# A change to a kernel

A Trainium2 kernel in raw Bass. Each change is traced through the code before it is run; then its result is given, and at the end why.

## The inputs

From the reference program:

~~~python
D_MODEL = 1024
BATCH = 1
SEQ = 256
DEPTH = 2
HEAD_DIM = 64
CHUNK = 64
Q_BLOCK = 128
N_HEADS_A = 8
N_HEADS_B = 8
N_HEADS_C = 8
N_HEADS_D = 8
N_KV_D = 2
LEFT_CHUNKS_C = 8
REL_CLIP = 128
WINDOW_D = 128
WINDOW_CHUNKS_D = WINDOW_D // CHUNK
D_FF = 2816
D_PLE = 256
EPS = 1e-6
NEG = -1e30
A_W = N_HEADS_A * HEAD_DIM
B_W = N_HEADS_B * HEAD_DIM
C_W = N_HEADS_C * HEAD_DIM
D_W = N_HEADS_D * HEAD_DIM
KV_W = N_KV_D * HEAD_DIM
MIX_EVEN = A_W + B_W
MIX_ODD = C_W + D_W
IN_EVEN = 3 * A_W + N_HEADS_A + 3 * B_W
IN_ODD = 3 * C_W + D_W + 2 * KV_W
kernel_name = 'hybrid_streaming_fox_sb_chunk_swa'
_drawn_inputs = setup_inputs
def setup_inputs(seed: int = 0) -> dict:
    key = jax.random.key(seed)
    ks = jax.random.split(key, 24)
    f32 = jnp.float32
    ne = (DEPTH + 1) // 2
    no = DEPTH // 2
    def w(k, shape, fan_in):
        return jax.random.normal(k, shape, f32) * fan_in ** -0.5
    def gain(k, shape):
        return 1.0 + 0.01 * jax.random.normal(k, shape, f32)
    return {
        'x': jax.random.normal(ks[0], (BATCH, SEQ, D_MODEL), f32),
        'p': jax.random.normal(ks[1], (DEPTH, BATCH, SEQ, D_PLE), f32),
        'ln_ffn1': gain(ks[2], (DEPTH, D_MODEL)),
        'w_ffn1_gu': w(ks[3], (DEPTH, D_MODEL, 2 * D_FF), D_MODEL),
        'w_ffn1_down': w(ks[4], (DEPTH, D_FF, D_MODEL), D_FF),
        'ln_mix': gain(ks[5], (DEPTH, D_MODEL)),
        'w_in_even': w(ks[6], (ne, D_MODEL, IN_EVEN), D_MODEL),
        'b_forget': 1.0 + 5.0 * jax.random.uniform(ks[7], (ne, N_HEADS_A), f32),
        'w_out_even': w(ks[8], (ne, MIX_EVEN, D_MODEL), MIX_EVEN),
        'w_in_odd': w(ks[9], (no, D_MODEL, IN_ODD), D_MODEL),
        'rel_bias': 0.1 * jax.random.normal(ks[10], (no, N_HEADS_C, 2 * REL_CLIP + 1), f32),
        'sinks': 0.5 * jax.random.normal(ks[11], (no, N_HEADS_D), f32),
        'w_out_odd': w(ks[12], (no, MIX_ODD, D_MODEL), MIX_ODD),
        'ln_ffn2': gain(ks[13], (DEPTH, D_MODEL)),
        'w_ffn2_gu': w(ks[14], (DEPTH, D_MODEL, 2 * D_FF), D_MODEL),
        'w_ffn2_down': w(ks[15], (DEPTH, D_FF, D_MODEL), D_FF),
        'ln_ple': gain(ks[16], (DEPTH, D_MODEL)),
        'w_ple_gate': w(ks[17], (DEPTH, D_MODEL, D_MODEL), D_MODEL),
        'w_ple_proj': w(ks[18], (DEPTH, D_PLE, D_MODEL), D_PLE),
        'ln_final': gain(ks[19], (D_MODEL,)),
    }
def setup_inputs(seed=0):
    import zlib
    import numpy as np
    out = dict(_drawn_inputs(seed))
    spreads = {}
    factors = {'ln_ffn1': 8.0,
     'ln_mix': 8.0,
     'rel_bias': 31.774,
     'sinks': 7.806,
     'ln_ffn2': 8.0,
     'ln_ple': 64.0,
     'ln_final': 32.215}
    for name, (base, spread) in spreads.items():
        noise = np.random.default_rng([zlib.crc32(name.encode()), seed]).standard_normal(out[name].shape)
        drawn = base * np.exp(spread * noise) if base else spread * noise
        out[name] = __import__('jax').numpy.asarray(drawn.astype(out[name].dtype))
    for name, factor in factors.items():
        out[name] = (out[name] * factor).astype(out[name].dtype)
    return out
~~~

## The kernel

This version passes the check below. Parts that the changes do not touch are left out, as marked.

~~~python
from contextlib import ExitStack
import concourse.bass as bass
from concourse import mybir
ALU = mybir.AluOpType
ACT = mybir.ActivationFunctionType
AX_X = mybir.AxisListType.X
F32 = mybir.dt.float32
F32R = mybir.dt.float32r
BF16 = mybir.dt.bfloat16
I32 = mybir.dt.int32
P = 128
D_MODEL, SEQ, D_FF, D_PLE, DEPTH = 1024, 256, 2816, 256, 2
HD = 64
HEADS = 8
GROUP_W = HEADS * HD
CHUNK = 64
REL_CLIP = 128
KD = D_MODEL // P
KF = D_FF // P
KPLE = D_PLE // P
TOK = SEQ // P
EPS = 1e-6
BIG = 1e30
RING = 4
CH = KD * 256
CH_DOWN = (KF // 2) * P
LOGITS = 3 * P
MAGIC = 0x5F3759DF
NO_SIGN = 0x7FFFFFFF
SCALE = HD ** -0.5
class Phase:
    def __init__(self, kind, layer, which, c0, chunks, units):
        self.kind, self.layer, self.which, self.c0, self.chunks = kind, layer, which, c0, chunks
# ... lines 34 to 36 left out
    for layer in range(DEPTH):
        for kind, which, chunks, unit in (
            ("gu", 0, 2 * KF // 2, CH // 2), ("down", 0, 2 * KD, CH_DOWN // 2),
            ("in", 0, 12 if layer == 0 else 9, CH // 2), ("out", 0, 4, CH // 2),
            ("gu", 1, 2 * KF // 2, CH // 2), ("down", 1, 2 * KD, CH_DOWN // 2),
            ("proj", 0, 1, CH // 2), ("gate", 0, 4, CH // 2),
        ):
# ... lines 44 to 46 left out
def in_tiles(layer):
    tiles = []
    chunk = 0
    for group in range(2):
        neg = not (layer == 0 and group == 1)
        scale = -SCALE if neg else SCALE
# ... lines 53 to 62 left out
        for what in "qkv":
            for j in range(2):
                for n in range(2):
                    if what == "v":
                        tiles.append((chunk, 0, "v", (group, j, n), 1.0))
                    else:
                        tiles.append((chunk, n * P, what, 4 * group + 2 * j + n, scale if what == "q" else 1.0))
                chunk += 1
    return tiles
PLE_TILES = [("p", m) for m in range(KD)] + [("g", m) for m in range(KD)]
# ... lines 73 to 79 stand in the diff
            T += KD
        elif ph.kind == "in":
            tiles = in_tiles(ph.layer)
            ends += [T + sum(t[0] <= r for t in tiles) for r in range(ph.chunks)]
            T += len(tiles)
        elif ph.kind == "out":
            ends += [T + KD + 2 * r + 2 for r in range(ph.chunks)]
            T += 2 * KD
# ... lines 88 to 96 left out
def trunk(nc, x, p, ln_ffn1, w_ffn1_gu, w_ffn1_down, ln_mix, w_in_even, b_forget, w_out_even, w_in_odd,
# ... lines 98 to 101 left out
    for ph in phases:
# ... lines 103 to 109 left out
    with ExitStack() as ctx:
        def sb(name, shape, dt):
            return ctx.enter_context(nc.sbuf_tensor(name, shape, dt))
        def sem(name):
            return ctx.enter_context(nc.semaphore(name))
        xT = sb("xT", [P, KD, SEQ], F32)
        xsA = sb("xsA", [P, KD, 2, SEQ], F32R)
        raw = sb("raw", [P, RING, CH], F32)
        wsp = sb("wsp", [P, RING, 2, CH], F32R)
        with ExitStack() as region:
            osp = region.enter_context(nc.sbuf_tensor("osp", [P, KD, 2, SEQ], F32R))
            qT = region.enter_context(nc.sbuf_tensor("qT", [P, 8, SEQ], F32))
            kT = region.enter_context(nc.sbuf_tensor("kT", [P, 8, SEQ], F32))
            vN = region.enter_context(nc.sbuf_tensor("vN", [P, TOK, 2 * GROUP_W], F32))
        with ExitStack() as region:
            hankel = region.enter_context(nc.sbuf_tensor("hankel", [P, HEADS, 257], F32))
        with ExitStack() as region:
            xin = region.enter_context(nc.sbuf_tensor("xin", [P, TOK, D_MODEL], F32))
            gin = region.enter_context(nc.sbuf_tensor("gin", [P, P], F32))
            proj = region.enter_context(nc.sbuf_tensor("proj", [P, KD, SEQ], F32))
            yT = region.enter_context(nc.sbuf_tensor("yT", [P, KD, SEQ], F32))
            yN = region.enter_context(nc.sbuf_tensor("yN", [P, TOK, D_MODEL], F32))
# ... lines 132 to 135 left out
        with ExitStack() as region:
            pin = region.enter_context(nc.sbuf_tensor("pin", [P, TOK, D_PLE], F32))
            region.enter_context(nc.sbuf_tensor("pin_pad", [P, 6 * 2 * SEQ - TOK * D_PLE], F32))
            psp = region.enter_context(nc.sbuf_tensor("psp", [P, KPLE, 2, SEQ], F32R))
        bias = sb("bias", [P, HEADS, LOGITS], F32)
        probs = sb("probs", [P, 2, LOGITS], F32)
# ... lines 142 to 148 stand in the diff
        ident = sb("ident", [P, P], F32)
        cumtri = sb("cumtri", [P, 2 * P], F32)
        negtri = sb("negtri", [P, P], F32)
        negones = sb("negones", [P, P], F32)
        gains = sb("gains", [P, (4 * DEPTH + 1) * KD], F32)
        gate_n = sb("gate_n", [P, 2, SEQ], F32)
        silu = sb("silu", [P, SEQ], F32)
        hidden = sb("hidden", [P, SEQ], F32)
        tile_s = sb("tile_s", [P, SEQ], F32)
# ... lines 158 to 163 stand in the diff
        nhalf = sb("nhalf", [P, 2], F32)
        rcol = sb("rcol", [P, 2], F32)
        rtmp = sb("rtmp", [P, 2], F32)
        wf_raw = sb("wf_raw", [P, KD, HEADS], F32)
        wf = sb("wf", [P, 2, KD, HEADS], F32R)
        bf = sb("bf", [P, HEADS], F32)
        nsink = sb("nsink", [P, HEADS], F32)
        fl = sb("fl", [P, TOK, HEADS], F32)
# ... lines 172 to 178 left out
        ps = ctx.enter_context(nc.psum_tensor("ps", [P, 8, 512], F32))
        BANK_S, BANK_PT, BANK_F = 4, 6, 7
        BANK_O = (3, 7)
        BANK_COL, BANK_ROW = 7, 6
        landed = [sem(f"landed{s}") for s in range(RING)]
        hi = sem("hi")
# ... lines 185 to 190 stand in the diff
        gains_t, gains_ready = sem("gains_t"), sem("gains_ready")
        gu_cross, gu_sum, gu_norm = sem("gu_cross"), sem("gu_sum"), sem("gu_norm")
        gu_silu, gu_prod, gu_hi, gu_lo = sem("gu_silu"), sem("gu_prod"), sem("gu_hi"), sem("gu_lo")
        resid, xs_hi, xs_lo = sem("resid"), sem("xs_hi"), sem("xs_lo")
        sq_ready, sq_added = sem("sq_ready"), sem("sq_added")
        col_done, row_done = sem("col_done"), sem("row_done")
        nstep, rcol_ready, rdiag_ready, rstd_ready = sem("nstep"), sem("rcol_ready"), sem("rdiag_ready"), sem("rstd_ready")
        qk_ready, v_ready = sem("qk_ready"), sem("v_ready")
        f_biased = sem("f_biased")
# ... lines 200 to 206 stand in the diff
        exp_done, pt_done, pt_ready = sem("exp_done"), sem("pt_done"), sem("pt_ready")
        sb_abs, sb_e, sb_log, sb_sp, incl_done, sb_a = sem("sb_abs"), sem("sb_e"), sem("sb_log"), sem("sb_sp"), sem("incl_done"), sem("sb_a")
        norm_step, probs_ready, pv_done = sem("norm_step"), sem("probs_ready"), sem("pv_done")
        os_hi, os_lo = sem("os_hi"), sem("os_lo")
# ... lines 211 to 218 stand in the diff
            col = (norm % 4) * DEPTH * KD + (norm // 4) * KD + m if norm < 4 * DEPTH else 4 * DEPTH * KD + m
            return gains[:, col:col + 1]
        def stream(norm):
            return xsB if norm == 4 else xsA
        heads = [(layer, group, h) for layer in range(DEPTH) for group in range(2) for h in range(HEADS)]
# ... lines 224 to 226 left out
        def head_q(g):
            _, group, h = heads[g]
# ... lines 229 to 242 left out
        def in_units(ph, n):
            tiles = IN_TILES[ph.layer]
            ends = n + 1 == len(tiles) or tiles[n + 1][0] > tiles[n][0]
# ... lines 246 to 263 left out
        def weight_source(ph, r):
            i = ph.layer
            if ph.kind == "gu":
                w = (w_ffn1_gu, w_ffn2_gu)[ph.which]
                pair, up = r
                return w[i].rearrange("(k p) n -> p k n", p=P)[:, :, bass.ds(pair * 256 + up * D_FF, 256)]
            if ph.kind == "down":
                w = (w_ffn1_down, w_ffn2_down)[ph.which]
                m, half = r
                return w[i].rearrange("(k p) n -> p k n", p=P)[:, half * (KF // 2):(half + 1) * (KF // 2), bass.ds(m * P, P)]
            if ph.kind == "in":
                w = (w_in_even, w_in_odd)[i]
                if i == 1 and r >= 6:
                    r = (8, 6, 7)[r - 6]
                col = r * 256 + (HEADS if i == 0 and r >= 6 else 0)
                return w[0].rearrange("(k p) n -> p k n", p=P)[:, :, col:col + 256]
            if ph.kind == "out":
                w = (w_out_even, w_out_odd)[i]
                return w[0].rearrange("(k p) n -> p k n", p=P)[:, :, r * 256:(r + 1) * 256]
            if ph.kind == "gate":
                return w_ple_gate[i].rearrange("(k p) n -> p k n", p=P)[:, :, r * 256:(r + 1) * 256]
            return w_ple_proj[i].rearrange("(k p) n -> p k n", p=P)
        block = ctx.enter_context(nc.Block())
        @block.sync
        def _(sp):
            def load(ph, r, c, lap=0):
                if not (isinstance(lap, int) and c < RING):
# ... lines 291 to 304 stand in the diff
                    for r in range(RING):
                        load(ph, (r // 2, r % 2), c0 + r)
                    with sp.Fori(0, (ph.chunks - RING - 2) // RING) as i:
                        for r in range(RING):
                            load(ph, (2 * i + (r + RING) // 2, r % 2), c0 + RING + r, lap=i)
# ... lines 310 to 319 left out
            for half, written in enumerate((y_low, y_high)):
                for t in range(TOK):
                    sp.wait_ge(written, t + 1)
                    sl = slice(512 * half, 512 * (half + 1))
                    sp.dma_start(out_rows[:, t, sl], yN[:, t, sl]).then_inc(stored, 16)
            sp.wait_ge(stored, 2 * 16 * TOK)
        @block.gpsimd
        def _(pool):
            made = [0]
            def const(ins):
                made[0] += 1
                ins.then_inc(consts, 1)
            def settle():
                pool.wait_ge(consts, made[0])
            const(pool.memset(ident[:], 0.0))
            settle()
            diag = dict(compare_op=ALU.not_equal, base=0, pattern=[[-1, P]], channel_multiplier=1)
            const(pool.affine_select(out=ident[:], in_=ident[:], fill=1.0, **diag))
            const(pool.memset(identb[:], 0.0))
            const(pool.memset(cumtri[:], 1.0))
            const(pool.memset(negtri[:], -1.0))
# ... lines 341 to 347 stand in the diff
                                     base=0, pattern=[[1, P]], channel_multiplier=-1))
            const(pool.affine_select(out=negtri[:], in_=negtri[:], fill=0.0, compare_op=ALU.is_ge,
                                     base=0, pattern=[[-1, P]], channel_multiplier=1))
            const(pool.affine_select(out=mask_sb[:], in_=mask_sb[:], fill=-BIG, compare_op=ALU.is_gt,
                                     base=0, pattern=[[1, P]], channel_multiplier=-1))
# ... lines 353 to 360 stand in the diff
                            allow_small_or_imprecise_dtypes=True))
            const(pool.memset(rel_sb[:], 0.0))
            const(pool.memset(sqsum[:], 0.0))
# ... lines 364 to 393 stand in the diff
                if h >= 2:
                    pool.wait_ge(logits_ready, 2 * (soft_no[g - 2] + 1))
                pool.tensor_scalar(bias_swa[:, h % 2], dist_swa[:], 2.0 ** -(h + 1), None, ALU.mult).then_inc(swa_bias, 1)
            for norm in range(6, 9):
                squares(norm)
        @block.scalar
        def _(act):
            ptr = [0]
# ... lines 402 to 409 stand in the diff
                               ACT.Copy).then_inc(hi, 1)
            def phase_of(u):
                return [ph for ph in phases if ph.c0 <= u // 2][-1]
            def advance(to):
                while ptr[0] < min(to, 2 * n_chunks):
                    split_unit(ptr[0], phase_of(ptr[0]))
                    ptr[0] += 1
            state = {"T": 0}
            def hidden_step(F, T, b, f, units):
                act.wait_ge(tile_done, T)
                act.activation(cross[:], ps[:, b:b + 3:2, SEQ:], ACT.Copy).then_inc(gu_cross, 1)
# ... lines 421 to 425 left out
                act.activation(hff[:, f, 0, :], hidden[:], ACT.Copy).then_inc(gu_hi, 1)
            def gate_up(ph):
# ... lines 428 to 448 left out
                state["T"] += 2 * KF
            def next_tile():
                state["T"] += 1
                act.wait_ge(tile_done, state["T"])
            def new_stream(norm, m):
                R = KD * norm + m
# ... lines 455 to 476 stand in the diff
            act.activation(wf[:, 0], wf_raw[:], ACT.Copy).then_inc(wf_hi, 1)
            act.wait_ge(rel_ext, 1)
            act.dma_start(rel_scratch.ap(), rel_sb[:]).then_inc(rel_out, 16)
            advance(2 * RING)
            def down(ph, norm):
                for m in range(KD):
                    state["T"] += 1
                    new_stream(norm, m)
                    if m < KD - 1:
                        advance(2 * (ph.c0 + 2 * m + 6))
            def mixer_in(ph, norm):
                if ph.layer == 1:
                    act.wait_ge(tile_done, state["T"])
                    src = bass.AP(rel_scratch, 0, [[1, P], [3 * P, HEADS], [1, 257]])
                    act.dma_start(hankel[:], src).then_inc(rel_back, 16)
                for n, (chunk, col, what, idx, scale) in enumerate(IN_TILES[ph.layer]):
                    next_tile()
                    if is_v(what):
# ... lines 495 to 500 left out
                        act.activation(vN[:, t, start:start + w], ps[:, in_bank(n), 0:w], ACT.Copy,
                                       scale=rcol[:, t:t + 1]).then_inc(v_ready, 1)
                    if not slots(ph.layer, n):
                        advance(in_units(ph, n))
                    if ph.layer == 1 and (what, idx) == ("vd", 0):
# ... lines 506 to 511 stand in the diff
                        act.activation(fa[:], fa[:], ACT.Exp, scale=-1.0).then_inc(f_act, 1)
                        act.wait_ge(f_act, 1)
                        act.activation(fa[:], fa[:], ACT.Ln, bias=1.0).then_inc(f_act, 1)
                    for i in slots(ph.layer, n):
                        attention_step(ph.layer, i)
                        advance(in_units(ph, n))
            def attention_step(layer, i):
                first, n = 2 * HEADS * layer, 2 * HEADS
                g = first + i
                if i < n:
                    s, b = g % 2, soft_no[g]
                    if not is_sb[g]:
                        for t in range(TOK):
                            act.wait_ge(logits_ready, 2 * b + t + 1)
                            sl = slice(0, P) if t == 0 else slice(P, LOGITS)
                            act.activation(probs[:, s, sl], probs[:, s, sl], ACT.Exp, bias=negmax[:, s, t:t + 1],
                                           scale=-1.0, accum_out=rowsum[:, g % 4, t:t + 1]).then_inc(exp_done, 1)
                        if g >= 3 * HEADS:
                            h = heads[g][2]
                            for t in range(TOK):
                                act.activation(sinkexp[:, g % 4, t:t + 1], nsink[:, h:h + 1], ACT.Exp,
                                               bias=negmax[:, s, t:t + 1], scale=-1.0).then_inc(exp_done, 1)
                    else:
                        k = stick_no[g]
                        act.wait_ge(sb_abs, k + 1)
                        act.activation(probs[:, s], probs[:, s], ACT.Exp, scale=-1.0).then_inc(sb_e, 1)
                        act.wait_ge(sb_e, k + 1)
                        act.activation(probs[:, s], probs[:, s], ACT.Ln, bias=1.0).then_inc(sb_log, 1)
                if 1 <= i <= n and not is_sb[g - 1]:
                    b = soft_no[g - 1]
                    act.wait_ge(pt_done, b + 1)
                    if g - 1 >= 2:
                        act.wait_ge(pv_done, g - 2)
                    act.activation(probsT[:, (g - 1) % 2], ps[:, BANK_PT, 0:LOGITS], ACT.Copy).then_inc(pt_ready, 1)
                if 1 <= i <= n and is_sb[g - 1]:
                    k = stick_no[g - 1]
                    act.wait_ge(incl_done, k + 1)
                    if g - 1 >= 2:
                        act.wait_ge(pv_done, g - 2)
                    act.activation(probsT[:, (g - 1) % 2], ps[:, BANK_S + (g - 1) % 2, 0:LOGITS], ACT.Exp).then_inc(sb_a, 1)
                if 3 <= i and (g - 3) % 2 == 1:
                    pair = (g - 3) // 2
                    act.wait_ge(pv_done, 2 * pair + 2)
                    act.activation(osp[:, pair % KD, 0, :], ps[:, BANK_O[pair % 2], 0:SEQ], ACT.Copy).then_inc(os_hi, 1)
            def mixer_out(ph, norm):
# ... lines 557 to 561 left out
                act.wait_ge(pv_done, 2 * HEADS * (ph.layer + 1))
# ... lines 563 to 604 left out
        def _(dve):
            ptr = [0]
            def split_unit(u, ph, lap=0):
                c, half = u // 2, u % 2
# ... lines 609 to 614 left out
            def advance(to):
                while ptr[0] < min(to, 2 * n_chunks):
                    split_unit(ptr[0], phase_of(ptr[0]))
                    ptr[0] += 1
            state = {"T": 0, "n": 0, "o": 0, "h": 0}
            def hidden_step(F, T, b, f, units):
                dve.wait_ge(tile_done, T)
                dve.wait_ge(gu_cross, F + 1)
                dve.tensor_tensor(cross[:], ps[:, b:b + 3:2, 0:SEQ], cross[:], ALU.add).then_inc(gu_sum, 1)
                dve.wait_ge(gu_sum, F + 1 + GU_START)
                dve.tensor_tensor(gate_n[:], cross[:], rstd[:].unsqueeze(1).broadcast_to([P, 2, SEQ]),
                                  ALU.mult).then_inc(gu_norm, 1)
# ... lines 627 to 629 left out
                dve.tensor_tensor(hidden[:], silu[:], gate_n[:, 1], ALU.mult).then_inc(gu_prod, 1)
# ... lines 631 to 633 left out
                dve.tensor_tensor(hff[:, f, 1, :], hidden[:], hff[:, f, 0, :].bitcast(F32), ALU.subtract).then_inc(gu_lo, 1)
# ... lines 635 to 655 left out
            def next_tile():
                state["T"] += 1
                dve.wait_ge(tile_done, state["T"])
            def low_part(norm, m):
                R = KD * norm + m
                if norm == 8:
                    return
                dve.wait_ge(xs_hi, R + 1)
                xs = stream(norm)
                dve.wait_ge(resid, R + 1)
                dve.scalar_tensor_tensor(xs[:, m, 1, :], xT[:, m], gain(norm, m), xs[:, m, 0, :].bitcast(F32),
                                         ALU.mult, ALU.subtract).then_inc(xs_lo, 1)
            def inverse_root(norm):
                def step(ins):
# ... lines 670 to 677 stand in the diff
                for _ in range(2):
                    step(dve.tensor_tensor(rtmp[:], rcol[:], rcol[:], ALU.mult))
                    step(dve.tensor_tensor(rtmp[:], rtmp[:], nhalf[:], ALU.mult))
                    step(dve.scalar_tensor_tensor(rcol[:], rtmp[:], 1.5, rcol[:], ALU.add, ALU.mult))
                step(dve.tensor_tensor(rtmp[:], rcol[:], rcol[:], ALU.mult))
                step(dve.tensor_tensor(rtmp[:], rtmp[:], nhalf[:], ALU.mult))
                last = dve.scalar_tensor_tensor(rcol[:], rtmp[:], 1.5, rcol[:], ALU.add, ALU.mult)
# ... lines 685 to 688 left out
                for t in range(TOK):
                    dve.tensor_scalar(rdiag[:, t], ident[:], rcol[:, t:t + 1], None, ALU.mult).then_inc(rdiag_ready, 1)
                dve.wait_ge(row_done, norm + 1)
                dve.tensor_scalar(rstd[:], ps[:, BANK_ROW, 0:SEQ], -1.0, None, ALU.mult).then_inc(rstd_ready, 1)
                dve.wait_ge(rstd_ready, norm + 1)
            dve.memset(rtmp[:], 0.0).then_inc(gu_sum, GU_START)
# ... lines 695 to 710 stand in the diff
            dve.tensor_scalar(nsink[:], nsink[:], -1.0, None, ALU.mult).then_inc(f_step, 1)
            dve.wait_ge(wf_hi, 1)
            dve.tensor_tensor(wf[:, 1], wf_raw[:], wf[:, 0].bitcast(F32), ALU.subtract).then_inc(wf_lo, 1)
# ... lines 714 to 719 stand in the diff
                    state["h"] += 1
                    dve.wait_ge(tile_half, state["h"])
                    dve.scalar_tensor_tensor(xT[:, m], ps[:, m % 2, SEQ:], 0.5, tile_s[:], ALU.mult, ALU.add).then_inc(resid, 1)
                    if m < KD - 1:
                        advance(ptr[0] + 1)
                    low_part(norm, m)
                    if m < KD - 1:
                        advance(2 * (ph.c0 + 2 * m + 6))
            def forget_gate():
# ... lines 729 to 740 left out
                dve.scalar_tensor_tensor(logf[:], fl[:], 0.0, fa[:], ALU.min, ALU.subtract).then_inc(f_step, 1)
            def mixer_in(ph, norm):
                for n, (chunk, col, what, idx, scale) in enumerate(IN_TILES[ph.layer]):
# ... lines 744 to 747 left out
                    if not is_v(what):
                        dst = (qT if what == "q" else kT)[:, idx, :]
                        dve.scalar_tensor_tensor(dst, ps[:, bank, 0:SEQ], scale, rstd[:], ALU.mult, ALU.mult).then_inc(qk_ready, 1)
# ... lines 751 to 754 left out
                    if ph.layer == 0 and n == 3:
                        dve.wait_ge(fcum_done, 1)
                        dve.tensor_copy(fcum[:], ps[:, BANK_F, 0:TOK * HEADS].rearrange("p (t h) -> p t h", t=TOK)).then_inc(f_step, 1)
                        dve.wait_ge(f_step, 4)
                    if ph.layer == 0 and 4 <= n < 4 + HEADS:
# ... lines 760 to 762 left out
                        dve.scalar_tensor_tensor(bias[:, h, 0:P], fk[:, 0:P], fcum[:, 0, h:h + 1], mask_causal[:, 0:P],
                                                 ALU.subtract, ALU.add)
                        dve.scalar_tensor_tensor(bias[:, h, P:], fk, fcum[:, 1, h:h + 1], mask_causal[:, P:],
                                                 ALU.subtract, ALU.add).then_inc(bias_ready, 1)
                    for i in slots(ph.layer, n):
                        attention_step(ph.layer, i, in_units(ph, n - 1))
# ... lines 769 to 775 stand in the diff
                    _, group, h = heads[g]
                    dve.wait_ge(scores_done, g + 1)
                    S = ps[:, BANK_S + s, 0:LOGITS]
                    if g >= 2:
                        if is_sb[g - 2]:
# ... lines 781 to 797 left out
                if i < n and not is_sb[g]:
                    def step(ins):
                        state["o"] += 1
                        ins.then_inc(norm_step, 1)
                        dve.wait_ge(norm_step, state["o"])
# ... lines 803 to 812 left out
                if i < n and is_sb[g]:
                    dve.wait_ge(sb_log, stick_no[g] + 1)
                    dve.scalar_tensor_tensor(probs[:, s], S, 0.0, probs[:, s], ALU.max, ALU.add).then_inc(sb_sp, 1)
                if 3 <= i and (g - 3) % 2 == 1:
                    pair = (g - 3) // 2
                    dve.wait_ge(os_hi, pair + 1)
                    dve.tensor_tensor(osp[:, pair % KD, 1, :], ps[:, BANK_O[pair % 2], 0:SEQ], osp[:, pair % KD, 0, :].bitcast(F32),
                                      ALU.subtract).then_inc(os_lo, 1)
            def mixer_out(ph, norm):
                for m in range(KD):
# ... lines 823 to 825 left out
                    dve.tensor_tensor(xT[:, m], ps[:, out_bank(ph.layer, m), 0:SEQ], xT[:, m], ALU.add).then_inc(half_resid, 1)
# ... lines 827 to 879 left out
            for t in range(TOK):
                dve.wait_ge(y_turned, t + 1)
                dve.tensor_scalar(yN[:, t, 0:512], ps[:, 4 + t, :], rcol[:, t:t + 1], None, ALU.mult).then_inc(y_low, 1)
        @block.tensor
        def _(pe):
            reader = {}
            def reuse(bank):
                if bank in reader:
                    pe.wait_ge(*reader[bank])
# ... lines 889 to 902 left out
            def chunk_w(slot, k, col, width=256):
                base = k * width + col
                return wsp[:, slot, 0, base:base + P], wsp[:, slot, 1, base:base + P]
            def tile8(bank, slot, col, xs, xs_base=None, sem_=None, form=product):
                for k in range(KD):
                    ready = (sem_, xs_base + k + 1) if xs_base is not None else None
                    mm = form(bank, chunk_w(slot, k, col), xs[:, k], k == 0, k == KD - 1, ready)
# ... lines 910 to 916 stand in the diff
                    mm = pe.matmul(ps[:, BANK_COL, t:t + 1], sqsum[:, t * P:(t + 1) * P], cumtri[:, 2 * P - 1:2 * P],
                                   start=True, stop=True)
                mm.then_inc(col_done, 1)
            def spread_rows(norm):
                if norm == 2 or norm == 6:
                    pe.wait_ge(pt_ready, soft_no[-1] + 1 if norm == 6 else HEADS)
                for t in range(TOK):
                    pe.wait_ge(rdiag_ready, 2 * norm + t + 1)
                    mm = pe.matmul(ps[:, BANK_ROW, t * P:(t + 1) * P], negones[:], rdiag[:, t], start=True, stop=True)
                mm.then_inc(row_done, 1)
            def chunk_ready(c, lap=0):
                pe.wait_ge(lo, 2 * c + 2 + 2 * RING * lap)
            def gate_up(ph, norm):
                c0, F0 = ph.c0, ph.F0
                xs = stream(norm)
                for r in range(2):
                    chunk_ready(c0 + r)
                    for n in range(2):
                        bank = 2 * r + n
# ... lines 936 to 946 stand in the diff
                    for r in range(RING):
                        c, pair = c0 + 2 + r, 1 + r // 2
                        chunk_ready(c, lap=i)
                        for n in range(2):
# ... lines 951 to 955 left out
            def down(ph, norm):
                half = KF // 2
                R0 = KD * (norm + 1)
                def row_tile(m, lap=0):
                    bank = m % 2
                    for part in range(2):
                        c = ph.c0 + 2 * m + part
                        chunk_ready(c, lap)
                        for k in range(half):
                            f = part * half + k
                            ready = (gu_lo, ph.F0 + f + 1) if m == 0 else None
                            mm = wide_product(bank, chunk_w(c % RING, k, 0, P), hff[:, f], f == 0, f == KF - 1, ready)
                    mm.then_inc(tile_done, 1)
# ... lines 969 to 971 left out
                with pe.Fori(0, KD // 2 - 1) as i:
                    for m in (2, 3):
                        pe.wait_ge(resid, R0 + m - 1 + 2 * i)
# ... lines 975 to 977 left out
            def token_tile(out_, t, xs, weights):
                for k in range(KD):
# ... lines 980 to 983 left out
                    mm = pe.matmul(out_, xlo, w[:, 0], start=False, stop=k == KD - 1)
                return mm
            def forget_logits(xs):
                pe.wait_ge(wf_lo, 1)
                for t in range(TOK):
                    out_ = ps[:, BANK_F, 2 * HEADS * t:2 * HEADS * (t + 1)]
                    for k in range(KD):
                        mm = pe.matmul(out_, xs[:, k, 0, t * P:(t + 1) * P], wf[:, :, k, :], start=k == 0, stop=True,
                                       skip_group_check=k > 0)
                        mm = pe.matmul(out_[:, 0:HEADS], xs[:, k, 1, t * P:(t + 1) * P], wf[:, 0, k, :], start=False,
                                       stop=True, skip_group_check=True)
                mm.then_inc(fl_done, 1)
# ... lines 996 to 1047 left out
            def scores_pair(g):
# ... lines 1049 to 1058 left out
                for t, sl, keys in ((0, slice(0, P), P), (1, slice(P, LOGITS), SEQ)):
                    for e in (g, g + 1):
                        rows, qt = head_q(e)
                        mm = pe.matmul(ps[:, BANK_S + e % 2, sl], qT[rows, qt, t * P:(t + 1) * P], kT[rows, head_k(e), 0:keys],
# ... lines 1063 to 1065 left out
            def middle(g):
                s = g % 2
                if not is_sb[g]:
# ... lines 1069 to 1071 left out
                    for b in range(3):
                        mm = pe.transpose(ps[:, BANK_PT, b * P:(b + 1) * P], probs[:, s, b * P:(b + 1) * P], ident[:])
# ... lines 1074 to 1081 left out
            def values_pair(g):
# ... lines 1083 to 1096 left out
                for e in (g, g + 1):
                    rows = slice(HD * (e % 2), HD * (e % 2 + 1))
                    pe.matmul(ps[rows, BANK_O[pair % 2], 0:SEQ], vN[:, 0, head_v(e):head_v(e) + HD], probsT[:, e % 2, 0:SEQ],
                              start=True, stop=False)
                for e in (g, g + 1):
                    rows = slice(HD * (e % 2), HD * (e % 2 + 1))
# ... lines 1103 to 1127 left out
            def out_half(ph, m, half, norm):
# ... lines 1129 to 1131 left out
                for k in range(KD // 2):
                    f = KD // 2 * half + k
                    ready = (os_lo, KD * ph.layer + f + 1) if m == 0 else None
                    mm = product(bank, chunk_w(c % RING, f, (m % 2) * P), osp[:, f], k == 0, k == KD // 2 - 1, ready)
                mm.then_inc(tile_done, 1)
                reader[bank] = (half_resid, KD * ph.layer + m + 1) if half == 0 else (resid, KD * (norm + 1) + m + 1)
            def mixer_out(ph, norm):
# ... lines 1139 to 1143 left out
                for m in range(KD):
                    out_half(ph, m, 1, norm)
                    if m == 5:
                        pe.wait_ge(in_p, 16 * (ph.layer + 1))
                        for k in range(KPLE):
                            for t in range(TOK):
                                mm = pe.transpose(ps[:, 5, k * SEQ + t * P:k * SEQ + (t + 1) * P], pin[:, t, k * P:(k + 1) * P], ident[:])
                        mm.then_inc(p_t, 1)
            def ple(ph_proj, ph_gate, norm):
                for kind, m in PLE_TILES:
# ... lines 1154 to 1157 left out
                    if kind == "p":
                        if m == 0:
                            pe.wait_ge(p_lo, ph_proj.layer + 1)
                        for k in range(KPLE):
                            mm = product(bank, chunk_w(c % RING, k, m * P, D_MODEL), psp[:, k], k == 0, k == KPLE - 1)
                        mm.then_inc(tile_done, 1)
                    else:
                        tile8(bank, c % RING, (m % 2) * P, stream(norm), KD * norm if m == 0 else None, xs_lo)
                    reader[bank] = (proj_ready if kind == "p" else g_norm, KD * ph_proj.layer + m + 1)
                    if (kind, m) == ("p", 4):
                        column_sums(norm)
# ... lines 1169 to 1185 stand in the diff
                if ph.kind == "gu":
                    gate_up(ph, norm)
                elif ph.kind == "down":
                    down(ph, norm)
                    norm += 1
# ... lines 1191 to 1198 left out
            def result(half):
                for t in range(TOK):
                    bank = (4, 0)[half] + t
                    reuse(bank)
                    for j in range(4):
                        m = 4 * half + j
                        pe.wait_ge(y_ready, m + 1)
                        mm = pe.transpose(ps[:, bank, j * P:(j + 1) * P], yT[:, m, t * P:(t + 1) * P], ident[:])
                    mm.then_inc(y_turned, 1)
# ... lines 1208 to 1228 left out
~~~

## The check

Each version is built for the chip and then run in the instruction-level simulator with its race detector on. The run must end, and the outputs must be finite and agree with the reference within bounds. A version can fail by a data race, a semaphore race, a deadlock, NaN or inf, wrong values, a read of memory that it has not written, or a refusal by the build. The simulator fills memory that was never written with NaN and refuses most reads of bytes that still belong to an earlier tile. The race detector takes semaphore waits and drains, with what follows from them, as order. Queue order serves between TensorE's matmuls and transposes, except in the row-tile case below; on another engine it does not order a compute instruction's write after an earlier compute instruction's read, whatever the distance. It also counts as data races, when nothing orders them, two engines on one PSUM bank and 32-partition quadrant, reads included; two matmuls from different row tiles of one tiling mode into one bank and quadrant; and two Pool instructions in which different Q7 cores both read or both write the same 16 partitions, the cores being counted from each operand's start partition. A wait on an engine's compute instruction covers its earlier compute instructions. Most reads of SBUF or PSUM bytes last written under another tensor's name are refused, padding included.

## Change 1, to the kernel above

~~~diff
--- before.py
+++ after.py
@@ -73,7 +73,7 @@
 def ple_bank(kind, m):
     return m % 4 if kind == "g" else (m + 4) % 6
 def chunk_ends(phases):
-    ends, T = [], KD
+    ends, T = [], 0
     for ph in phases:
         if ph.kind == "down":
             ends += [T + r // 2 + 1 for r in range(ph.chunks)]
@@ -142,7 +142,6 @@
         probsT = sb("probsT", [P, 2, LOGITS], F32)
         bias_swa = sb("bias_swa", [P, 2, LOGITS], F32)
         mask_causal = sb("mask_causal", [P, LOGITS], F32)
-        mask_chunk = sb("mask_chunk", [P, LOGITS], F32)
         dist_swa = sb("dist_swa", [P, LOGITS], F32)
         mask_sb = sb("mask_sb", [P, P], BF16)
         identb = sb("identb", [P, P], BF16)
@@ -158,6 +157,7 @@
         sq = sb("sq", [P, 2, SEQ], F32)
         cross = sq
         sqsum = sb("sqsum", [P, SEQ], F32)
+        ssum = sb("ssum", [P, 2], F32)
         rstd = sb("rstd", [P, SEQ], F32)
         rdiag = sb("rdiag", [P, TOK, P], F32)
         var = sb("var", [P, 2], F32)
@@ -185,6 +185,7 @@
         lo = sem("lo")
         tile_done = sem("tile_done")
         in_x, in_g, in_p, in_small = sem("in_x"), sem("in_g"), sem("in_p"), sem("in_small")
+        in_w0, x_turned, sq_nat = sem("in_w0"), sem("x_turned"), sem("sq_nat")
         in_rel, rel_out, rel_back, rel_ext = sem("in_rel"), sem("rel_out"), sem("rel_back"), sem("rel_ext")
         consts = sem("consts")
         dist_abs, dist_done = sem("dist_abs"), sem("dist_done")
@@ -200,7 +201,7 @@
         wf_hi, wf_lo, fl_done, f_step, f_act = sem("wf_hi"), sem("wf_lo"), sem("fl_done"), sem("f_step"), sem("f_act")
         half_resid, tile_half = sem("half_resid"), sem("tile_half")
         fcum_done, fk_done, bias_ready = sem("fcum_done"), sem("fk_done"), sem("bias_ready")
-        chunk_bias = sem("chunk_bias")
+        chunk_bias, chunk_mask = sem("chunk_bias"), sem("chunk_mask")
         swa_bias = sem("swa_bias")
         k_swapped = sem("k_swapped")
         scores_done, logits_ready = sem("scores_done"), sem("logits_ready")
@@ -211,8 +212,9 @@
         p_t, p_hi, p_lo = sem("p_t"), sem("p_hi"), sem("p_lo")
         proj_ready, g_norm, g_sig, g_prod = sem("proj_ready"), sem("g_norm"), sem("g_sig"), sem("g_prod")
         y_ready, y_turned, y_low, y_high, stored = sem("y_ready"), sem("y_turned"), sem("y_low"), sem("y_high"), sem("stored")
-        N_CONSTS, N_IDENT = 21, 2
+        N_CONSTS, N_IDENT = 18, 2
         GU_START = 2
+        WARM = 10
         def gu_bank(f):
             return 4 * (f // 2 % 2) + f % 2
         def gain(norm, m):
@@ -291,14 +293,14 @@
                     sp.wait_ge(lo, 2 * (c - RING) + 2 + 2 * RING * lap)
                 k, n = (KF // 2, P) if ph.kind == "down" else (KPLE, D_MODEL) if ph.kind == "proj" else (KD, 256)
                 dst = raw[:, c % RING, 0:k * n].rearrange("p (k n) -> p k n", k=k)
-                sp.dma_start(dst, weight_source(ph, r)).then_inc(landed[c % RING], 16)
+                if isinstance(lap, int) and c == 0:
+                    sp.dma_start(dst[:, 0:k // 2], weight_source(ph, r)[:, 0:k // 2]).then_inc(in_w0, 16)
+                    sp.dma_start(dst[:, k // 2:], weight_source(ph, r)[:, k // 2:]).then_inc(landed[0], 16)
+                else:
+                    sp.dma_start(dst, weight_source(ph, r)).then_inc(landed[c % RING], 16)
             x_rows = x[0].rearrange("(t p) d -> p t d", p=P)
             for t in range(TOK):
                 sp.dma_start(xin[:, t, :], x_rows[:, t, :]).then_inc(in_x, 16)
-            for n, g in enumerate((ln_ffn1, ln_mix, ln_ffn2, ln_ple)):
-                rows = DEPTH * KD
-                sp.dma_start(gin[n * rows:(n + 1) * rows, :], g.rearrange("l (k p) -> (l k) p", p=P)).then_inc(in_g, 16)
-            sp.dma_start(gin[4 * DEPTH * KD:(4 * DEPTH + 1) * KD, :], ln_final.rearrange("(k p) -> k p", p=P)).then_inc(in_g, 16)
             for ph in phases:
                 c0 = ph.c0
                 if ph.kind == "gu":
@@ -341,7 +343,6 @@
             const(pool.memset(negones[:], -1.0))
             const(pool.memset(mask_sb[:], 0.0))
             const(pool.memset(mask_causal[:], 0.0))
-            const(pool.memset(mask_chunk[:], 0.0))
             settle()
             const(pool.affine_select(out=identb[:], in_=identb[:], fill=1.0, **diag))
             const(pool.affine_select(out=cumtri[:, 0:P], in_=cumtri[:, 0:P], fill=0.0, compare_op=ALU.is_ge,
@@ -353,8 +354,6 @@
             for col in (0, 2 * P):
                 const(pool.affine_select(out=mask_causal[:, col:col + P], in_=mask_causal[:, col:col + P], fill=BIG,
                                          compare_op=ALU.is_ge, base=0, pattern=[[-1, P]], channel_multiplier=1))
-            for col in (CHUNK, 2 * P + CHUNK):
-                const(pool.memset(mask_chunk[0:CHUNK, col:col + CHUNK], BIG))
             const(pool.iota(dist_swa[:, 0:P], pattern=[[-1, P]], base=0, channel_multiplier=1,
                             allow_small_or_imprecise_dtypes=True))
             const(pool.iota(dist_swa[:, P:], pattern=[[-1, 2 * P]], base=P, channel_multiplier=1,
@@ -364,30 +363,25 @@
             assert made[0] == N_CONSTS, made[0]
             def squares(norm):
                 for m in range(KD):
-                    R = KD * norm + m
+                    R = KD * (norm - 1) + m
                     pool.wait_ge(sq_ready, R + 1)
                     if m == 0:
-                        if norm:
-                            pool.wait_ge(col_done, norm)
+                        if norm > 1:
+                            pool.wait_ge(col_done, norm - 1)
                         pool.tensor_copy(sqsum[:], sq[:, R % 2]).then_inc(sq_added, 1)
                     else:
                         pool.wait_ge(sq_added, R)
                         pool.tensor_tensor(sqsum[:], sqsum[:], sq[:, R % 2], ALU.add).then_inc(sq_added, 1)
             settle()
-            squares(0)
             pool.wait_ge(dist_abs, 1)
-            pool.wait_ge(sq_added, KD)
             for rows, col, n in ((0, CHUNK, CHUNK), (0, P, CHUNK), (0, 2 * P + CHUNK, CHUNK), (CHUNK, P, P)):
                 pool.memset(dist_swa[rows:rows + CHUNK, col:col + n], BIG * 100).then_inc(dist_done, 1)
             pool.wait_ge(dist_done, 4)
             for norm in range(1, 6):
                 squares(norm)
-            pool.wait_ge(rel_back, 16)
-            pool.wait_ge(pv_done, 2 * HEADS)
-            for n, (col, far) in enumerate(((0, P), (P, 2 * P), (2 * P, P))):
-                pool.tensor_tensor(bias[:, :, col:col + P],
-                                   mask_chunk[:, col:col + P].unsqueeze(1).broadcast_to([P, HEADS, P]),
-                                   hankel[:, :, far:far - P:-1], ALU.subtract).then_inc(chunk_bias, 1)
+            pool.wait_ge(chunk_bias, 3)
+            for col in (CHUNK, 2 * P + CHUNK):
+                pool.memset(bias[0:CHUNK, :, col:col + CHUNK], BIG).then_inc(chunk_mask, 1)
             pool.wait_ge(dist_done, 4)
             for h in range(HEADS):
                 g = 3 * HEADS + h
@@ -402,8 +396,11 @@
             def split_unit(u, ph, lap=0):
                 c, half = u // 2, u % 2
                 s, n = c % RING, ph.unit
+                if u == 0 and isinstance(lap, int):
+                    act.wait_ge(in_w0, 16)
+                if half == 0 and not (u == 0 and isinstance(lap, int)) or u == 1 and isinstance(lap, int):
+                    act.wait_ge(landed[s], 16 * (c // RING + 1) + 16 * lap)
                 if half == 0:
-                    act.wait_ge(landed[s], 16 * (c // RING + 1) + 16 * lap)
                     if c >= RING:
                         act.wait_ge(tile_done, tile_end[c - RING] + 2 * RING * lap)
                 act.activation(wsp[:, s, 0, half * n:(half + 1) * n], raw[:, s, half * n:(half + 1) * n],
@@ -455,22 +452,38 @@
                 act.wait_ge(resid, R + 1)
                 if norm < 8:
                     act.activation(stream(norm)[:, m, 0, :], xT[:, m], ACT.Copy, scale=gain(norm, m)).then_inc(xs_hi, 1)
-                if R >= 2:
-                    act.wait_ge(sq_added, R - 1)
+                if R >= KD + 2:
+                    act.wait_ge(sq_added, R - KD - 1)
                 act.activation(sq[:, R % 2], xT[:, m], ACT.Square).then_inc(sq_ready, 1)
                 if norm == 8:
                     act.activation(yT[:, m], xT[:, m], ACT.Copy, scale=gain(norm, m)).then_inc(y_ready, 1)
             nc.scalar.preload_act_table_set("silu_and_others")
+            for n, g in enumerate((ln_ffn1, ln_mix, ln_ffn2, ln_ple)):
+                rows = DEPTH * KD
+                act.dma_start(gin[n * rows:(n + 1) * rows, :], g.rearrange("l (k p) -> (l k) p", p=P)).then_inc(in_g, 16)
+            act.dma_start(gin[4 * DEPTH * KD:(4 * DEPTH + 1) * KD, :], ln_final.rearrange("(k p) -> k p", p=P)).then_inc(in_g, 16)
             act.dma_start(wf_raw[:], w_in_even[0].rearrange("(k p) n -> p k n", p=P)[:, :, 3 * GROUP_W:3 * GROUP_W + HEADS]).then_inc(in_small, 16)
             act.dma_start(bf[:], b_forget.broadcast_to([P, HEADS])).then_inc(in_small, 16)
             act.dma_start(nsink[:], sinks.broadcast_to([P, HEADS])).then_inc(in_small, 16)
-            state["T"] += KD
+            for t in range(TOK):
+                act.wait_ge(in_x, 16 * (t + 1))
+                act.activation(yN[:, t, :], xin[:, t, :], ACT.Square, accum_out=ssum[:, t:t + 1]).then_inc(sq_nat, 1)
+            def first_copies(b):
+                act.wait_ge(xs_lo, 2 * b + 2)
+                act.activation(xT[:, 2 * b:2 * b + 2, :], ps[:, 2 + b, :].rearrange("p (m t) -> p m t", m=2), ACT.Copy).then_inc(resid, 2)
             act.wait_ge(gains_ready, 1)
-            for m in range(KD):
-                new_stream(0, m)
-                if m in (1, 4):
-                    advance(ptr[0] + 1)
+            for b in range(4):
+                if b == 2:
+                    advance(2)
+                act.wait_ge(x_turned, b + 1)
+                for m in (2 * b, 2 * b + 1):
+                    act.activation(xsA[:, m, 0, :], ps[:, 2 + b, (m % 2) * SEQ:(m % 2 + 1) * SEQ], ACT.Copy,
+                                   scale=gain(0, m)).then_inc(xs_hi, 1)
+            first_copies(0)
+            first_copies(1)
             advance(4)
+            first_copies(2)
+            first_copies(3)
             act.wait_ge(consts, N_CONSTS)
             act.dma_start(rel_sb[:, 0:2 * REL_CLIP + 1], rel_bias[0]).then_inc(in_rel, 16)
             act.wait_ge(in_small, 48)
@@ -506,6 +519,11 @@
                         act.wait_ge(*written(1, n - 1))
                         act.dma_start(kT[0:HD, 5, :], kT[HD:P, 4, :]).then_inc(k_swapped, 16)
                         act.dma_start(kT[HD:P, 5, :], kT[0:HD, 4, :]).then_inc(k_swapped, 16)
+                    if ph.layer == 1 and n == 3:
+                        act.wait_ge(rel_back, 16)
+                        for col, far in ((0, P), (P, 2 * P), (2 * P, P)):
+                            act.activation(bias[:, :, col:col + P], hankel[:, :, far:far - P:-1], ACT.Copy,
+                                           scale=-1.0).then_inc(chunk_bias, 1)
                     if ph.layer == 0 and n == 0:
                         nc.scalar.preload_act_table_set("natural_log_exp_and_others")
                         act.wait_ge(f_step, 2)
@@ -670,8 +688,12 @@
                     state["n"] += 1
                     ins.then_inc(nstep, 1)
                     dve.wait_ge(nstep, state["n"])
-                dve.wait_ge(col_done, norm + 1)
-                step(dve.tensor_scalar(var[:], ps[:, BANK_COL, 0:TOK], 1.0 / D_MODEL, EPS, ALU.mult, ALU.add))
+                if norm:
+                    dve.wait_ge(col_done, norm)
+                else:
+                    dve.wait_ge(sq_nat, TOK)
+                sums = ps[:, BANK_COL, 0:TOK] if norm else ssum[:]
+                step(dve.tensor_scalar(var[:], sums, 1.0 / D_MODEL, EPS, ALU.mult, ALU.add))
                 step(dve.tensor_scalar(rcol[:].bitcast(I32), var[:].bitcast(I32), 1, None, ALU.logical_shift_right))
                 step(dve.tensor_scalar(rcol[:].bitcast(I32), rcol[:].bitcast(I32), -1.0, float(MAGIC), ALU.mult, ALU.add))
                 step(dve.tensor_scalar(nhalf[:], var[:], -0.5, None, ALU.mult))
@@ -695,16 +717,14 @@
             dve.wait_ge(gains_t, 1)
             dve.tensor_copy(gains[:], ps[:, 6, 0:(4 * DEPTH + 1) * KD]).then_inc(gains_ready, 1)
             dve.wait_ge(gains_ready, 1)
-            for m in range(KD):
-                dve.wait_ge(tile_done, m + 1)
-                dve.tensor_copy(xT[:, m], ps[:, m % 4, 0:SEQ]).then_inc(resid, 1)
-                if m:
-                    low_part(0, m - 1)
-                if m in (2, 5):
-                    advance(ptr[0] + 1)
-            low_part(0, KD - 1)
+            for b in range(4):
+                if b == 2:
+                    advance(2)
+                dve.wait_ge(xs_hi, 2 * b + 2)
+                for m in (2 * b, 2 * b + 1):
+                    dve.scalar_tensor_tensor(xsA[:, m, 1, :], ps[:, 2 + b, (m % 2) * SEQ:(m % 2 + 1) * SEQ], gain(0, m),
+                                             xsA[:, m, 0, :].bitcast(F32), ALU.mult, ALU.subtract).then_inc(xs_lo, 1)
             advance(4)
-            state["T"] = KD
             dve.wait_ge(consts, N_CONSTS)
             dve.tensor_scalar(dist_swa[:].bitcast(I32), dist_swa[:].bitcast(I32), NO_SIGN, None, ALU.bitwise_and).then_inc(dist_abs, 1)
             dve.wait_ge(in_small, 48)
@@ -714,6 +734,7 @@
             dve.wait_ge(in_rel, 16)
             dve.tensor_copy(rel_sb[:, 257:], rel_sb[:, 256:257].broadcast_to([HEADS, 3 * P - 257])).then_inc(rel_ext, 1)
             def down(ph, norm):
+                dve.wait_ge(resid, KD)
                 for m in range(KD):
                     next_tile()
                     dve.scalar_tensor_tensor(tile_s[:], ps[:, m % 2, 0:SEQ], 0.5, xT[:, m], ALU.mult, ALU.add).then_inc(tile_half, 1)
@@ -769,7 +790,7 @@
             def attention_step(layer, i, units):
                 first, n = 2 * HEADS * layer, 2 * HEADS
                 if layer == 1 and i == 0:
-                    dve.wait_ge(chunk_bias, 3)
+                    dve.wait_ge(chunk_mask, 2)
                 g = first + i
                 s = g % 2
                 if i < n:
@@ -910,7 +931,7 @@
                 mm.then_inc(tile_done, 1)
                 return mm
             def column_sums(norm):
-                pe.wait_ge(sq_added, KD * (norm + 1))
+                pe.wait_ge(sq_added, KD * norm)
                 if norm in (2, 6):
                     pe.wait_ge(os_lo, KD * (1 + norm // 6))
                 for t in range(TOK):
@@ -936,11 +957,12 @@
                         reuse(bank)
                         tile8(bank, (c0 + r) % RING, n * P, xs, KD * norm if (r, n) == (0, 0) else None, xs_lo,
                               form=wide_product)
-                        if (r, n) == (0, 0):
+                        if (r, n) == (0, 0) and norm:
                             column_sums(norm)
                         if (r, n) == (1, 0):
                             spread_rows(norm)
                 pe.wait_ge(rstd_ready, norm + 1)
+                pe.wait_ge(resid, KD)
                 if ph.which == 1:
                     pe.wait_ge(p_lo, ph.layer + 1)
                 with pe.Fori(0, (ph.chunks - 2) // RING) as i:
@@ -1169,17 +1191,20 @@
                     if (kind, m) == ("g", 0):
                         spread_rows(norm)
             pe.wait_ge(consts, N_IDENT)
+            for _ in range(WARM):
+                pe.matmul(ps[:, 0, 0:P], ident[:], ident[:], start=True, stop=True)
             pe.wait_ge(in_g, 16 * 5)
             G = (4 * DEPTH + 1) * KD
             pe.transpose(ps[:, 6, 0:G], gin[0:G, :], ident[0:G, 0:G]).then_inc(gains_t, 1)
-            pe.wait_ge(in_x, 16 * TOK)
-            for m in range(KD):
-                if m >= 4:
-                    pe.wait_ge(resid, m - 3)
-                for t in range(TOK):
-                    mm = pe.transpose(ps[:, m % 4, t * P:(t + 1) * P], xin[:, t, m * P:(m + 1) * P], ident[:])
-                mm.then_inc(tile_done, 1)
-                reader[m % 4] = (resid, m + 1)
+            for t in range(TOK):
+                pe.wait_ge(in_x, 16 * (t + 1))
+                for m in range(KD):
+                    col = (m % 2) * SEQ + t * P
+                    mm = pe.transpose(ps[:, 2 + m // 2, col:col + P], xin[:, t, m * P:(m + 1) * P], ident[:])
+                    if t == TOK - 1 and m % 2 == 1:
+                        mm.then_inc(x_turned, 1)
+            for b in range(4):
+                reader[2 + b] = (resid, 2 * b + 2)
             pe.wait_ge(consts, N_CONSTS)
             norm = 0
             for n, ph in enumerate(phases):
~~~

### Trace

1. The diff in order.
   - `chunk_ends` starts `T` at 0 instead of KD.
   - `mask_chunk` goes. `ssum` [P,2] and the semaphores `in_w0`, `x_turned`, `sq_nat`, `chunk_mask` come. `N_CONSTS` goes 21 to 18, and `WARM` = 10.
   - Sync: chunk 0 is loaded as two DMAs (`in_w0`, `landed[0]`), and the gain loads move to the ACT queue.
   - Pool: the `mask_chunk` code and `squares(0)` go, squares are renumbered by `norm - 1`, and `bias` gets two memsets.
   - ACT: `split_unit` waits, the `sq_added` offset, squares of `xin` into `yN`/`ssum`, the first stream read from PSUM banks 2 to 5, `first_copies`, and the chunk bias at n == 3.
   - DVE: `inverse_root(0)` from `ssum`, low parts from PSUM, `resid` waits, and the `chunk_mask` wait.
   - PE: `column_sums` renumbered, warm matmuls, x transposes into banks 2 to 5 with `in_x` waits per t, and `reader` for banks 2 to 5.

2. Is `N_CONSTS` right? One memset of `mask_chunk` and two loop memsets go: 21 - 3 = 18. It is.

3. Tile counts. The x transposes no longer increment `tile_done`. ACT drops `state["T"] += KD`, DVE drops `state["T"] = KD`, and `chunk_ends` starts at 0. The first gate tile makes `tile_done` 1 for all of them.

4. Chunk 0. `dst[:, 0:4]` is 4*256 = 1024 columns, which is the unit CH // 2. Unit 0 waits `in_w0` 16 and unit 1 waits `landed[0]` 16. Chunk 4 then waits 16*(1+1) = 32, and `landed[0]` receives 16 + 16. Each half has its own semaphore, so neither wait can be met by the other half.

5. Squares. ACT at norm 1, m 0 has R = 8 and uses slot 0; Pool's R is 0, slot 0, waiting `sq_ready` 1. At R = 10 ACT waits `sq_added` 1, and slot 0 was read by add 1. `column_sums(1)` waits 8, `squares(2)` waits `col_done` 1, and `inverse_root(1)` waits `col_done` 1. Norm 8 gives 64 and 8. The counts agree.

6. First stream on PSUM. `x_turned` rises at t = 1, m = 1, 3, 5, 7. For b = 0 ACT waits 1, reads bank 2 twice and raises `xs_hi` to 2. DVE waits 2, reads bank 2 and raises `xs_lo` to 2. ACT meanwhile reads bank 3. `first_copies(0)` waits `xs_lo` 2 before reading bank 2 again. For b = 3 the values are 8 and bank 5. No two engines meet in a bank.

7. PE reuse. Tiles (r,n) = (1,0) and (1,1) take banks 2 and 3 and wait `resid` 2 and 4, which follow both readers. Banks 4 and 5 come only after `pe.wait_ge(resid, KD)`. Bank 6 held the gains; DVE read it before producing `rdiag`, which `spread_rows(0)` waits for. Warm matmuls write bank 0, where later PE writes follow in queue order.

8. Could the start deadlock? Chunk 0 needs `lo` 2 from DVE `advance(2)` at b == 2, fed by ACT `advance(2)` after `xs_hi` 4. Chunk 1 needs `lo` 4, fed by ACT `advance(4)` after `first_copies(1)`, which needs `xs_lo` 4. DVE reaches that after its own `advance(2)`. `resid` 8 follows without needing a PE gate tile. There is no cycle.

9. `resid` now has two producers. ACT raises it to 8; DVE's first increment comes in `down`, after `dve.wait_ge(resid, KD)`. ACT and DVE increments are therefore ordered.

10. Early use of `yN`. It lies in the bytes of a shared region and is written by the squares. Later writes of other names there go through `rstd`, which follows `dve.wait_ge(sq_nat, TOK)`. `yN` is not read until DVE rewrites it. `ssum` is written by `accum_out` under its own name, and both columns precede `sq_nat` 2.

11. Chunk bias. ACT waits `rel_back` 16, then writes `bias` columns 0:128, 128:256 and 256:384, so all 384 are fresh. Pool waits `chunk_bias` 3 and writes BIG at rows 0:64, columns 64:128 and 320:384, the same cells as the old mask. BIG minus a small number rounds to BIG. DVE waits `chunk_mask` 2. Does ACT's later `osp` write race its own read of `hankel`? The chain `chunk_bias`, Pool, DVE logits, PE, `pv_done` orders it. The slot table is left out; the `n == 3` block stands ahead of the slots of that tile.

12. The `in_x` waits. Sync issues, with nothing between, `sp.dma_start(xin[:, t, :], x_rows[:, t, :]).then_inc(in_x, 16)` for t = 0 and 1. Both are in flight on one semaphore, which can end at 32. The old PE waited `16 * TOK` = 32, which only both full completions can meet. The new lines are `act.wait_ge(in_x, 16 * (t + 1))` and `pe.wait_ge(in_x, 16 * (t + 1))`, so at t = 0 each waits 16.

13. Can 16 be reached without all of DMA 0? Each DMA spans 128 partitions, so 16 engines each post +1. The Trainium skill's page "DMA: Bandwidth & Descriptors" states that completion is not FIFO per issuing engine, and that when two DMAs in flight share one semaphore, early engine completions of the second can fill the first one's count. For example, 15 from t = 0 and 1 from t = 1 meet the wait while part of `xin[:, 0, :]` is unwritten.

14. Does another line close this? ACT's instructions before the wait are the table preload and the gain and small-weight DMA starts. PE's earlier waits are `consts` and `in_g`, which come from Pool and the ACT queue. Neither orders the first x load against the second, and sync does not wait between them. The t = 0 square and the first eight transposes therefore rest on a wait that either DMA's increments can meet.

15. Are other partial waits on shared DMA semaphores like this? `in_g` is waited at 80 and `in_small` at 48, both totals; chunk 0 has a semaphore per half. Only `in_x` at 16 is partial with two in flight.

16. Forecast. Counts, banks and the bias path hold. The `in_x` wait at 16 is ambiguous on every schedule, because both loads are issued together, and it comes at the very start. The expected result is a semaphore race on `in_x`. The remaining doubt is whether the detector treats same-queue loads as ordered.

Verdict before the run: it fails with a semaphore race (chance of passing: 17 in 100).

### Result

The version failed with a semaphore race.

~~~text
SemaphoreRace: Activation (I-830) waits for semaphore $107 in_x >= 16, which can be met by SP (I-52) (incremented it to 16) and also by SP (I-53) (incremented it to 32): on hardware the wait may pass after either.
~~~

## Trying a fix

Step 12 located the fault and step 13 gave its mechanism: the message's Activation wait is the t = 0 wait on `in_x` for 16, and SP (I-52) and SP (I-53) are the two `xin` loads. PE's t = 0 wait has the same slip. Each load needs a semaphore of its own.

~~~diff
--- before.py
+++ after.py
@@ -185,5 +185,6 @@
         lo = sem("lo")
         tile_done = sem("tile_done")
-        in_x, in_g, in_p, in_small = sem("in_x"), sem("in_g"), sem("in_p"), sem("in_small")
+        in_x = [sem(f"in_x{t}") for t in range(TOK)]
+        in_g, in_p, in_small = sem("in_g"), sem("in_p"), sem("in_small")
         in_w0, x_turned, sq_nat = sem("in_w0"), sem("x_turned"), sem("sq_nat")
         in_rel, rel_out, rel_back, rel_ext = sem("in_rel"), sem("rel_out"), sem("rel_back"), sem("rel_ext")
@@ -301,5 +302,5 @@
             x_rows = x[0].rearrange("(t p) d -> p t d", p=P)
             for t in range(TOK):
-                sp.dma_start(xin[:, t, :], x_rows[:, t, :]).then_inc(in_x, 16)
+                sp.dma_start(xin[:, t, :], x_rows[:, t, :]).then_inc(in_x[t], 16)
             for ph in phases:
                 c0 = ph.c0
@@ -467,5 +468,5 @@
             act.dma_start(nsink[:], sinks.broadcast_to([P, HEADS])).then_inc(in_small, 16)
             for t in range(TOK):
-                act.wait_ge(in_x, 16 * (t + 1))
+                act.wait_ge(in_x[t], 16)
                 act.activation(yN[:, t, :], xin[:, t, :], ACT.Square, accum_out=ssum[:, t:t + 1]).then_inc(sq_nat, 1)
             def first_copies(b):
@@ -1198,5 +1199,5 @@
             pe.transpose(ps[:, 6, 0:G], gin[0:G, :], ident[0:G, 0:G]).then_inc(gains_t, 1)
             for t in range(TOK):
-                pe.wait_ge(in_x, 16 * (t + 1))
+                pe.wait_ge(in_x[t], 16)
                 for m in range(KD):
                     col = (m % 2) * SEQ + t * P
~~~

Each `in_x[t]` receives 16 from one load only, so a wait for 16 means that this half of `xin` has landed, and both loads stay in flight together. One more semaphore is used, and the message's index $107 suggests room. A left-out use of `in_x` would break the build, though none is likely. A fault hidden behind this early race, in the reordered start or the chunk bias, is the larger risk. Chance of passing: 77 in 100.

The patched version passed the check.

The run confirms that with `in_x[t]` each wait for 16 is met by one load alone; the patched version was not run on a chip. The patch cures the fault and keeps the per-t start of ACT and PE, at the price of one more semaphore. The remark that no left-out line uses `in_x` was a guess; the build and run agree with it. The two wait edits were tested only together, and the message names only the Activation wait; PE's slip is read from the code.

## Why change 1 failed

A wait for at least a count is safe only if an increment that it does not count, and that could help meet it in place of one that it does count, is ordered after the wait or after the increments that it does count. The Trainium skill's page "DMA: Bandwidth & Descriptors" adds that completion is not FIFO per issuing engine. Before the change, PE's wait for `16 * TOK` needed both loads in full. A wait for 16 at t = 0 leaves the second load's increments uncounted, and they are ordered neither after the wait nor after the first load's increments.

A run on the chip could go wrong: ACT could square, and PE transpose, parts of `xin[:, 0, :]` that have not landed. The DMA page reports stale reads of this kind on trn2. This kernel was not run on a chip.

The trace in hindsight. The forecast was right, and steps 12 to 14 decided it. Step 8 has one false detail: it says that DVE reaches `xs_lo` 4 after its own `advance(2)`, but DVE raises `xs_lo` to 4 at b = 1, before the `advance(2)` at b == 2. Its conclusion that there is no cycle stands.

Step 11 leaned on the left-out slot table, and step 10 on the part of the shared regions that is left out. Step 10 also says that DVE rewrites `yN`; the printed DVE line rewrites columns 0:512 only, and the write that raises `y_high` for the other half is not printed. The result settles step 16's doubt: same-queue loads do not count as ordered here. The patched version changes only `in_x`, so its pass agrees with the conclusions of the other steps under this check.

To carry over. When a change replaces one wait for the total of several DMAs by partial waits on their shared semaphore, check whether an earlier wait separates the DMAs; if they can be in flight together, a partial count does not say that any one of them has landed.
